# A change to a kernel

A Trainium2 kernel in Tile. Each change is traced through the code before it is run; then its result is given, and at the end why.

## The reference

~~~python
import jax, jax.numpy as jnp
from jax import lax
import numpy as np
D_MODEL = 1024
BATCH = 1
SEQ = 512
DEPTH = 2
POOL_WINDOWS = (2, 4, 8, 16)
POOL_GROUPS = len(POOL_WINDOWS)
POOL_GROUP_DIM = D_MODEL // 8
POOL_DIM = POOL_GROUPS * POOL_GROUP_DIM
POOL_WMAX = max(POOL_WINDOWS)
HEAD_DIM = 64
N_Q_HEADS = D_MODEL // 128
N_KV_HEADS = 2
GQA_GROUP = N_Q_HEADS // N_KV_HEADS
ATTN_DIM = N_Q_HEADS * HEAD_DIM
KV_DIM = N_KV_HEADS * HEAD_DIM
WINDOW = 128
BLOCK = 128
ROPE_THETA = 500000.0
ROT_DIM = HEAD_DIM // 4
N_BRANCHES = 2
IN_DIM = POOL_DIM + ATTN_DIM + 2 * KV_DIM + N_BRANCHES * D_MODEL
D_FF = 2816
EPS = 1e-6
kernel_name = "hybrid_pool_swa_macaron"
def rmsnorm(x, g):
    xf = x.astype(jnp.float32)
    y = xf * lax.rsqrt(jnp.mean(xf * xf, axis=-1, keepdims=True) + EPS)
    return (y * g.astype(jnp.float32)).astype(x.dtype)
def swiglu(h, w_gu, w_down):
    g, u = jnp.split(h @ w_gu, 2, axis=-1)
    return (jax.nn.silu(g) * u) @ w_down
def pool_mixer(u, w_grp, scale):
    B, S, _ = u.shape
    uf = u.astype(jnp.float32)
    c = jnp.cumsum(uf, axis=1)
    c_pad = jnp.pad(c, ((0, 0), (POOL_WMAX, 0), (0, 0)))
    t = jnp.arange(S)
    outs = []
    for g, w in enumerate(POOL_WINDOWS):
        lo, hi = g * POOL_GROUP_DIM, (g + 1) * POOL_GROUP_DIM
        win_sum = c[:, :, lo:hi] - c_pad[:, POOL_WMAX - w:POOL_WMAX - w + S, lo:hi]
        count = jnp.minimum(t + 1, w).astype(jnp.float32)[None, :, None]
        outs.append(win_sum / count - uf[:, :, lo:hi])
    d = jnp.stack(outs, axis=2).astype(u.dtype)
    y = jnp.einsum('bsgc,gcd->bsgd', d, w_grp).reshape(B, S, POOL_DIM)
    return y * scale
def partial_rope(x, cos, sin):
    half = ROT_DIM // 2
    x1 = x[..., :half].astype(jnp.float32)
    x2 = x[..., half:ROT_DIM].astype(jnp.float32)
    c = cos[None, :, None, :]
    s = sin[None, :, None, :]
    rot = jnp.concatenate([x1 * c - x2 * s, x2 * c + x1 * s], axis=-1).astype(x.dtype)
    return jnp.concatenate([rot, x[..., ROT_DIM:]], axis=-1)
def swa_sink_attention(q, k, v, sinks):
    B, S = q.shape[0], q.shape[1]
    nb = S // BLOCK
    qb = q.reshape(B, nb, BLOCK, N_KV_HEADS, GQA_GROUP, HEAD_DIM)
    def with_prev(t):
        tb = t.reshape(B, nb, BLOCK, N_KV_HEADS, HEAD_DIM)
        prev = jnp.pad(tb[:, :-1], ((0, 0), (1, 0), (0, 0), (0, 0), (0, 0)))
        return jnp.concatenate([prev, tb], axis=2)
    kb, vb = with_prev(k), with_prev(v)
    s = jnp.einsum('bnqhgd,bnkhd->bnhgqk', qb, kb).astype(jnp.float32) * (HEAD_DIM ** -0.5)
    qi = jnp.arange(BLOCK)[:, None]
    ki = jnp.arange(2 * BLOCK)[None, :]
    diff = qi + BLOCK - ki
    band = (diff >= 0) & (diff < WINDOW)
    valid = (jnp.arange(nb)[:, None, None] > 0) | (ki[None] >= BLOCK)
    mask = band[None] & valid
    s = jnp.where(mask[None, :, None, None], s, -jnp.inf)
    sink = sinks.astype(jnp.float32).reshape(1, 1, N_KV_HEADS, GQA_GROUP, 1, 1)
    m = jnp.maximum(jnp.max(s, axis=-1, keepdims=True), sink)
    p = jnp.exp(s - m)
    denom = jnp.sum(p, axis=-1, keepdims=True) + jnp.exp(sink - m)
    p = (p / denom).astype(v.dtype)
    o = jnp.einsum('bnhgqk,bnkhd->bnqhgd', p, vb)
    return o.reshape(B, S, ATTN_DIM)
def setup_inputs(seed: int = 0) -> dict:
    key = jax.random.key(seed)
    ks = jax.random.split(key, 17)
    f32 = jnp.float32
    def w(k, shape, fan_in):
        return jax.random.normal(k, shape, f32) * (fan_in ** -0.5)
    def gain(k, shape):
        return 1.0 + 0.05 * jax.random.normal(k, shape, f32)
    L = DEPTH
    return {
        "x": jax.random.normal(ks[0], (BATCH, SEQ, D_MODEL), f32),
        "ln_ffn1": gain(ks[1], (L, D_MODEL)),
        "w_ffn1_gu": w(ks[2], (L, D_MODEL, 2 * D_FF), D_MODEL),
        "w_ffn1_down": w(ks[3], (L, D_FF, D_MODEL), D_FF),
        "ln_mix": gain(ks[4], (L, D_MODEL)),
        "w_in": w(ks[5], (L, D_MODEL, IN_DIM), D_MODEL),
        "pool_w": w(ks[6], (L, POOL_GROUPS, POOL_GROUP_DIM, POOL_GROUP_DIM), POOL_GROUP_DIM),
        "pool_scale": 1.0 + 0.1 * jax.random.normal(ks[7], (L, POOL_DIM), f32),
        "w_pool_branch": w(ks[8], (L, POOL_DIM, D_MODEL), POOL_DIM),
        "q_norm": gain(ks[9], (L, HEAD_DIM)),
        "k_norm": gain(ks[10], (L, HEAD_DIM)),
        "sinks": 0.5 * jax.random.normal(ks[11], (L, N_Q_HEADS), f32),
        "w_attn_branch": w(ks[12], (L, ATTN_DIM, D_MODEL), ATTN_DIM),
        "w_out": w(ks[13], (L, D_MODEL, D_MODEL), D_MODEL),
        "ln_ffn2": gain(ks[14], (L, D_MODEL)),
        "w_ffn2_gu": w(ks[15], (L, D_MODEL, 2 * D_FF), D_MODEL),
        "w_ffn2_down": w(ks[16], (L, D_FF, D_MODEL), D_FF),
    }
def reference(x, ln_ffn1, w_ffn1_gu, w_ffn1_down, ln_mix, w_in, pool_w, pool_scale,
              w_pool_branch, q_norm, k_norm, sinks, w_attn_branch, w_out,
              ln_ffn2, w_ffn2_gu, w_ffn2_down):
    B, S, _ = x.shape
    pos = jnp.arange(S, dtype=jnp.float32)
    inv_freq = ROPE_THETA ** (-jnp.arange(0, ROT_DIM, 2, dtype=jnp.float32) / ROT_DIM)
    ang = pos[:, None] * inv_freq[None, :]
    cos, sin = jnp.cos(ang), jnp.sin(ang)
    splits = [POOL_DIM, POOL_DIM + ATTN_DIM, POOL_DIM + ATTN_DIM + KV_DIM,
              POOL_DIM + ATTN_DIM + 2 * KV_DIM]
    for l in range(DEPTH):
        x = x + 0.5 * swiglu(rmsnorm(x, ln_ffn1[l]), w_ffn1_gu[l], w_ffn1_down[l])
        h = rmsnorm(x, ln_mix[l])
        z = h @ w_in[l]
        u_pool, q, k, v, gate_logits = jnp.split(z, splits, axis=-1)
        a = pool_mixer(u_pool, pool_w[l], pool_scale[l]) @ w_pool_branch[l]
        q = rmsnorm(q.reshape(B, S, N_Q_HEADS, HEAD_DIM), q_norm[l])
        k = rmsnorm(k.reshape(B, S, N_KV_HEADS, HEAD_DIM), k_norm[l])
        v = v.reshape(B, S, N_KV_HEADS, HEAD_DIM)
        q = partial_rope(q, cos, sin)
        k = partial_rope(k, cos, sin)
        b = swa_sink_attention(q, k, v, sinks[l]) @ w_attn_branch[l]
        g_pool, g_attn = jnp.split(jax.nn.sigmoid(gate_logits), N_BRANCHES, axis=-1)
        x = x + (g_pool * a + g_attn * b) @ w_out[l]
        x = x + 0.5 * swiglu(rmsnorm(x, ln_ffn2[l]), w_ffn2_gu[l], w_ffn2_down[l])
    return x
_drawn_inputs = setup_inputs
def setup_inputs(seed=0):
    import zlib
    import numpy as np
    out = dict(_drawn_inputs(seed))
    spreads = {}
    factors = {'q_norm': 8.0, 'k_norm': 8.0, 'sinks': 49.945}
    for name, (base, spread) in spreads.items():
        noise = np.random.default_rng([zlib.crc32(name.encode()), seed]).standard_normal(out[name].shape)
        drawn = base * np.exp(spread * noise) if base else spread * noise
        out[name] = __import__('jax').numpy.asarray(drawn.astype(out[name].dtype))
    for name, factor in factors.items():
        out[name] = (out[name] * factor).astype(out[name].dtype)
    return out
~~~

## The kernel

This version passes the check below.

~~~python
import numpy as np
import concourse.bass as bass
import concourse.tile as tile
from concourse import mybir
from concourse._compat import with_exitstack
F32 = mybir.dt.float32
F32R = mybir.dt.float32r
I32 = mybir.dt.int32
AF = mybir.ActivationFunctionType
ALU = mybir.AluOpType
AX = mybir.AxisListType
PSUM = bass.MemoryType.PSUM
P = 128
L = 2
S = 512
D = 1024
KT = D // P
FF = 2816
HALF = 11
NH = 2
NB = S // P
HQ = 8
HKV = 2
G = 4
HD = 64
ROT = 16
EPS = 1e-6
WIN = (2, 4, 8, 16)
CH = 1024
DN = (6, 5)
NEG = -1e30
TB = 6
RING = 20
SPREAD = 2
NORMS = (0,)
HEADS = ((1, 3, 4), (1, 5, 6), (2, 7, 8), (3, 9, 10))
ATT = tuple(tuple(6 + 3 * n + d for d in (0, 1, 2, 4, 5, 6, 7)) for n in range(8))
POOL = ((-3, -3, -2, -2), (-2, -2, -1, -1), (17, 18, 20, 20), (23, 24, 26, 26))
C_ID = 0
C_LQ = C_ID + P
C_LT = C_LQ + P
C_UT = C_LT + P
C_COS = C_UT + P
C_SIN = C_COS + NB * ROT
C_WC = C_SIN + NB * ROT
C_N = C_WC + 4 * 16
def _consts():
    c = np.zeros((P, C_N), np.float32)
    i = np.arange(P)
    c[:, C_ID:C_ID + P] = np.eye(P)
    c[:, C_LQ:C_LQ + P] = i[None, :] <= i[:, None]
    c[:, C_LT:C_LT + P] = i[:, None] <= i[None, :]
    c[:, C_UT:C_UT + P] = i[:, None] > i[None, :]
    inv = np.float32(500000.0) ** (-np.arange(0, ROT, 2, dtype=np.float32) / np.float32(ROT))
    ang = np.arange(S, dtype=np.float32)[:, None] * inv[None, :].astype(np.float32)
    cos, sin = np.cos(ang).astype(np.float32), np.sin(ang).astype(np.float32)
    cc = np.concatenate([cos, cos], 1).reshape(NB, P, ROT).transpose(1, 0, 2)
    ss = np.concatenate([-sin, sin], 1).reshape(NB, P, ROT).transpose(1, 0, 2)
    c[:, C_COS:C_COS + NB * ROT] = cc.reshape(P, -1)
    c[:, C_SIN:C_SIN + NB * ROT] = ss.reshape(P, -1)
    for g, w in enumerate(WIN):
        t = np.arange(16)
        c[:, C_WC + g * 16:C_WC + (g + 1) * 16] = (w / np.minimum(t + 1, w))[None, :]
    return c
class InOrder:
    def __init__(self, tc, engine):
        self.tc, self.engine = tc, engine
    def __getattr__(self, name):
        call = getattr(self.engine, name)
        return lambda *args, **kw: self.tc.keep_in_program_order(call(*args, **kw))
class Engines:
    def __init__(self, tc):
        nc = tc.nc
        self.tensor, self.vector, self.scalar, self.gpsimd, self.sync = (
            InOrder(tc, e) for e in (nc.tensor, nc.vector, nc.scalar, nc.gpsimd, nc.sync)
        )
@with_exitstack
def trunk(ctx, tc, xT, consts, vecs, rows, w_gu, w_dn, w_qkv, w_u, w_pool, w_gate, w_br, w_out, out):
    nc = Engines(tc)
    pool = lambda name, bufs, **kw: ctx.enter_context(tc.tile_pool(name=name, bufs=bufs, **kw))
    cp, wp, xp = pool("cp", 1), pool("wp", 3), pool("xp", 1)
    tp, sp = pool("tp", TB), pool("sp", 2)
    ps, pa = pool("ps", 4, space=PSUM), pool("pa", 1, space=PSUM)
    cst = cp.tile([P, C_N], F32, name="cst")
    vec = cp.tile([P, L, 3 * KT + 4], F32, name="vec")
    row = cp.tile([P, L, 2 * HD + HQ], F32, name="row")
    ones = cp.tile([P, P], F32, name="ones")
    x = xp.tile([P, KT, S], F32, name="x")
    nc.scalar.dma_start(out=vec, in_=vecs)
    nc.gpsimd.dma_start(out=row, in_=rows.rearrange("l n -> (l n)").partition_broadcast(P))
    nc.gpsimd.memset(ones, 1.0)
    nc.scalar.activation(out=sp.tile([P, 1], F32, name="warm"), in_=ones[:, 0:1], func=AF.Silu)
    ident = cst[:, C_ID:C_ID + P]
    def bc(ap, n, where=1):
        return ap.unsqueeze(where).broadcast_to([*ap.shape[:where], n, *ap.shape[where:]])
    def temp(name, dt=F32):
        return tp.tile([P, S], dt, name=name, tag="t")
    def split(hi, lo, src, scale=None):
        if scale is None:
            nc.scalar.copy(out=hi, in_=src)
            nc.vector.tensor_tensor(out=lo, in0=src, in1=hi.bitcast(F32), op=ALU.subtract)
        else:
            nc.scalar.activation(out=hi, in_=src, func=AF.Copy, scale=scale)
            nc.vector.scalar_tensor_tensor(
                out=lo, in0=src, scalar=scale, in1=hi.bitcast(F32), op0=ALU.mult, op1=ALU.subtract
            )
    class Weights:
        def __init__(self):
            self.plan, self.raw, self.done, self.at = [], [], [], 0
            for l in range(L):
                for f in range(2):
                    if f == 1:
                        self.plan += [("u", w_u[l, i], CH) for i in range(2)]
                        self.plan += [("qkv", w_qkv[l, i], CH) for i in range(6)]
                        self.plan += [("u", w_u[l, i], CH) for i in range(2, 4)]
                        self.plan += [("gate", w_gate[l, i], CH) for i in range(2 * KT)]
                        self.plan += [("br", w_br[l, i], CH) for i in range(KT)]
                        self.plan += [("out", w_out[l, i], CH) for i in range(KT)]
                    for h in range(NH):
                        for i in range(h * HALF, (h + 1) * HALF):
                            self.plan += [("gu", w_gu[l, f, i, j], CH) for j in range(2)]
                        for m in range(KT):
                            a = 0
                            for n in DN:
                                self.plan.append(("dn", w_dn[l, f, h, m, :, a * P:(a + n) * P], n * P))
                                a += n
        def load(self):
            if len(self.raw) < len(self.plan):
                _, src, n = self.plan[len(self.raw)]
                self.raw.append(wp.tile([P, CH], F32, name="raw"))
                nc.sync.dma_start(out=self.raw[-1][:, :n], in_=src)
        def new(self):
            self.done.append((wp.tile([P, CH], F32R, name="wh"), wp.tile([P, CH], F32R, name="wl")))
            return self.done[-1]
        def prep(self):
            c = len(self.done)
            if c < len(self.plan):
                wh, wl = self.new()
                n = self.plan[c][2]
                split(wh[:, :n], wl[:, :n], self.raw[c][:, :n])
                self.raw[c] = None
                self.load()
        def take(self, kind):
            c = self.at
            self.at += 1
            assert self.plan[c][0] == kind
            return self.done[c]
    W = Weights()
    def term(pt, i, n, wh, wl, ah, al):
        nc.tensor.matmul(pt, wh, ah, start=i == 0, stop=False)
        nc.tensor.matmul(pt, wh, al, start=False, stop=False)
        nc.tensor.matmul(pt, wl, ah, start=False, stop=i == n - 1)
    def gemm(pt, terms, hooks={}):
        for i, t in enumerate(terms):
            if i in hooks:
                hooks[i]()
            term(pt, i, len(terms), *t)
    def pairs(w, acts, base=0):
        cols = [slice((base + k) * P, (base + k + 1) * P) for k in range(len(acts))]
        return [(w[0][:, c], w[1][:, c], *a) for c, a in zip(cols, acts)]
    def mm():
        return ps.tile([P, S], F32, name="mm")
    def rsqrt(y, v):
        t = sp.tile(list(v.shape), F32, name="rs_t%d" % v.shape[1])
        nc.vector.tensor_scalar(
            out=y.bitcast(I32), in0=v.bitcast(I32), scalar1=1, scalar2=None, op0=ALU.logical_shift_right
        )
        nc.vector.tensor_scalar(
            out=y.bitcast(I32), in0=y.bitcast(I32), scalar1=-1.0, scalar2=float(0x5F3759DF),
            op0=ALU.mult, op1=ALU.add,
        )
        for _ in range(3):
            nc.vector.tensor_tensor(out=t, in0=y, in1=y, op=ALU.mult)
            nc.vector.scalar_tensor_tensor(out=t, in0=t, scalar=-0.5, in1=v, op0=ALU.mult, op1=ALU.mult)
            nc.vector.scalar_tensor_tensor(out=y, in0=t, scalar=1.5, in1=y, op0=ALU.add, op1=ALU.mult)
    class Norm:
        def __init__(self, gain):
            self.gain = gain
            self.acc = None
        def split(self, k):
            if k == 0:
                self.h = xp.tile([P, KT, S], F32R, name="xgh")
                self.l = xp.tile([P, KT, S], F32R, name="xgl")
            split(self.h[:, k, :], self.l[:, k, :], x[:, k, :], scale=self.gain[:, k:k + 1])
        def square(self, k):
            if self.acc is None:
                self.acc = xp.tile([P, S], F32, name="ssq")
                nc.scalar.activation(out=self.acc, in_=x[:, k, :], func=AF.Square)
            else:
                sq = temp("sq")
                nc.scalar.activation(out=sq, in_=x[:, k, :], func=AF.Square)
                nc.vector.tensor_tensor(out=self.acc, in0=self.acc, in1=sq, op=ALU.add)
        def sums(self):
            pt = pa.tile([P, S], F32, name="pt_tp")
            for b in range(NB):
                nc.tensor.matmul(
                    pt[:, b:b + 1], self.acc[:, b * P:(b + 1) * P], ones[:, 0:1], start=True, stop=True
                )
            v = sp.tile([P, NB], F32, name="rs_v")
            nc.vector.tensor_scalar(
                out=v, in0=pt[:, :NB], scalar1=1.0 / D, scalar2=EPS, op0=ALU.mult, op1=ALU.add
            )
            self.rstd = xp.tile([P, NB], F32, name="rstd")
            rsqrt(self.rstd, v)
            self.diag = tp.tile([P, NB, P], F32, name="diag", tag="t")
            nc.vector.tensor_tensor(
                out=self.diag, in0=bc(ident, NB), in1=bc(self.rstd, P, 2), op=ALU.mult
            )
        def spread(self):
            pr = pa.tile([P, S], F32, name="pt_pv")
            nc.tensor.matmul(pr, ones, self.diag.rearrange("p b t -> p (b t)"), start=True, stop=True)
            self.R = xp.tile([P, S], F32, name="R")
            nc.scalar.copy(out=self.R, in_=pr)
        def terms(self, w):
            return pairs(w, [(self.h[:, k, :], self.l[:, k, :]) for k in range(KT)])
    @with_exitstack
    def ffn(ctx, nm, nxt, last):
        hp = ctx.enter_context(tc.tile_pool(name="hp", bufs=1))
        hid = {}
        def hidden(i, pg, pu):
            g, u = temp("g"), temp("u")
            nc.vector.tensor_tensor(out=g, in0=pg, in1=nm.R, op=ALU.mult)
            nc.scalar.activation(out=g, in_=g, func=AF.Silu)
            nc.vector.tensor_tensor(out=u, in0=pu, in1=nm.R, op=ALU.mult)
            nc.vector.tensor_tensor(out=u, in0=u, in1=g, op=ALU.mult)
            hid[i] = hp.tile([P, S], F32R, name=f"hh{i}"), hp.tile([P, S], F32R, name=f"hl{i}")
            split(*hid[i], u)
        for h in range(NH):
            for i in range(HALF):
                pts = mm(), mm()
                if nm is first and h == i == 0:
                    both = [nm.terms(W.take("gu")) for _ in range(2)]
                    for k in range(KT):
                        for pt, t in zip(pts, both):
                            term(pt, k, KT, *t[k])
                    for k in range(KT):
                        nm.square(k)
                    nm.sums()
                    W.prep()
                    late = pts
                elif h == i == 0:
                    gemm(pts[0], nm.terms(W.take("gu")))
                    nm.sums()
                    W.prep()
                    gemm(pts[1], nm.terms(W.take("gu")))
                    late = pts
                else:
                    spread = {}
                    if h == 0 and i == 1:
                        spread = {SPREAD: lambda: (nm.spread(), hidden(0, *late))}
                    gemm(pts[0], nm.terms(W.take("gu")), spread)
                    W.prep()
                    gemm(pts[1], nm.terms(W.take("gu")))
                    hidden(i, *pts)
                W.prep()
            for m in range(KT):
                pd = mm()
                a = 0
                for n in DN:
                    w = W.take("dn")
                    for k, t in enumerate(pairs(w, [hid[a + j] for j in range(n)])):
                        term(pd, a + k, HALF, *t)
                    a += n
                    if a < HALF:
                        W.prep()
                nc.vector.scalar_tensor_tensor(
                    out=x[:, m, :], in0=pd, scalar=0.5, in1=x[:, m, :], op0=ALU.mult, op1=ALU.add
                )
                if h == NH - 1:
                    if nxt is not None:
                        nxt.split(m)
                        nxt.square(m)
                    if last:
                        nc.sync.dma_start(out=out[m * P:(m + 1) * P, :], in_=x[:, m, :])
                W.prep()
    @with_exitstack
    def mix(ctx, l, nm, nxt):
        mp = ctx.enter_context(tc.tile_pool(name="mp", bufs=1))
        rp = ctx.enter_context(tc.tile_pool(name="rp", bufs=RING))
        gains = row[:, l, 0:HD], row[:, l, HD:2 * HD]
        sinks = row[:, l, 2 * HD:]
        qs = [rp.tile([P, HQ, HD], F32, name="q", tag="r") for _ in range(NB)]
        wph, wpl = (rp.tile([P, 4 * P], F32R, name=n, tag="r") for n in ("wph", "wpl"))
        us = [rp.tile([P, S], F32, name="u", tag="r") for _ in WIN]
        kv = mp.tile([P, NB, 4, HD], F32, name="kv")
        qT = mp.tile([P, G, S], F32, name="qT")
        kT = mp.tile([P, S], F32, name="kT")
        ph, pl, ah, al = (mp.tile([P, 4, S], F32R, name=n) for n in ("ph", "pl", "ah", "al"))
        nsink = sp.tile([P, HQ], F32, name="nsink")
        nc.vector.tensor_scalar(out=nsink, in0=sinks, scalar1=-1.0, scalar2=None, op0=ALU.mult)
        def pooled(i, pt):
            nc.vector.tensor_tensor(out=us[i], in0=pt, in1=nm.R, op=ALU.mult)
        def window(g):
            w, cur, step = WIN[g], us[g], 1
            while step < w:
                nx = temp("win")
                nc.vector.tensor_copy(out=nx[:, :step], in_=cur[:, :step])
                nc.vector.tensor_tensor(out=nx[:, step:], in0=cur[:, step:], in1=cur[:, :S - step], op=ALU.add)
                cur, step = nx, step * 2
            yield
            nc.vector.tensor_tensor(
                out=cur[:, 0:16], in0=cur[:, 0:16], in1=cst[:, C_WC + g * 16:C_WC + (g + 1) * 16], op=ALU.mult
            )
            d = temp("d")
            nc.vector.scalar_tensor_tensor(
                out=d, in0=cur, scalar=1.0 / w, in1=us[g], op0=ALU.mult, op1=ALU.subtract
            )
            dh, dl = temp("dh", F32R), temp("dl", F32R)
            split(dh, dl, d)
            yield
            pt = pa.tile([P, S], F32, name="pt_pv")
            gemm(pt, [(wph[:, g * P:(g + 1) * P], wpl[:, g * P:(g + 1) * P], dh, dl)])
            yield
            split(ph[:, g, :], pl[:, g, :], pt, scale=vec[:, l, 3 * KT + g:3 * KT + g + 1])
            yield
        def rotate(z, n, cos, sin):
            shape = [*z.shape[:-1], ROT]
            ra = sp.tile(shape, F32, name="ra", tag="ra")
            rb = sp.tile(shape, F32, name="rb", tag="rb")
            nc.vector.tensor_tensor(out=ra, in0=z[..., 0:ROT], in1=cos, op=ALU.mult)
            nc.vector.tensor_tensor(out=rb[..., 0:8], in0=z[..., 8:16], in1=sin[..., 0:8], op=ALU.mult)
            nc.vector.tensor_tensor(out=rb[..., 8:16], in0=z[..., 0:8], in1=sin[..., 8:16], op=ALU.mult)
            nc.vector.tensor_tensor(out=z[..., 0:ROT], in0=ra, in1=rb, op=ALU.add)
        rs = mp.tile([P, NB, HQ + HKV], F32, name="hrs")
        def norms():
            ss = sp.tile([P, NB, HQ + HKV], F32, name="hss")
            for b in range(NB):
                sq = tp.tile([P, HQ, HD], F32, name="hsq", tag="t")
                nc.scalar.activation(out=sq, in_=qs[b], func=AF.Square)
                nc.vector.tensor_reduce(out=ss[:, b, 0:HQ], in_=sq, axis=AX.X, op=ALU.add)
            sq = tp.tile([P, NB, HKV, HD], F32, name="hsq", tag="t")
            nc.scalar.activation(out=sq, in_=kv[:, :, 0:HKV, :], func=AF.Square)
            nc.vector.tensor_reduce(out=ss[:, :, HQ:], in_=sq, axis=AX.X, op=ALU.add)
            flat = ss.rearrange("p b h -> p (b h)")
            nc.vector.tensor_scalar(out=flat, in0=flat, scalar1=1.0 / HD, scalar2=EPS, op0=ALU.mult, op1=ALU.add)
            rsqrt(rs.rearrange("p b h -> p (b h)"), flat)
            z = kv[:, :, 0:HKV, :]
            nc.vector.tensor_tensor(out=z, in0=z, in1=bc(rs[:, :, HQ:], HD, 3), op=ALU.mult)
            nc.vector.tensor_tensor(out=z, in0=z, in1=bc(bc(gains[1], HKV), NB), op=ALU.mult)
            rotate(z, HKV, *(
                bc(cst[:, c:c + NB * ROT].rearrange("p (b d) -> p b d", b=NB), HKV, 2) for c in (C_COS, C_SIN)
            ))
            nc.vector.tensor_scalar(out=rs, in0=rs, scalar1=HD ** -0.5, scalar2=None, op0=ALU.mult)
            yield
        def heads(b):
            z = qs[b]
            nc.vector.tensor_tensor(out=z, in0=z, in1=bc(gains[0], HQ), op=ALU.mult)
            rotate(z, HQ, *(bc(cst[:, c + b * ROT:c + (b + 1) * ROT], HQ) for c in (C_COS, C_SIN)))
            yield
            sl = slice(b * P, (b + 1) * P)
            pt = pa.tile([P, S], F32, name="pt_tp")
            for j in range(G):
                nc.tensor.transpose(
                    pt[:, j * P:(j + 1) * P], z[:, 2 * j:2 * j + 2, :].rearrange("p h d -> p (h d)"), ident
                )
            pk = pa.tile([P, S], F32, name="pt_pv")
            nc.tensor.transpose(pk[:, :P], kv[:, b, 0:2, :].rearrange("p h d -> p (h d)"), ident)
            yield
            nc.scalar.copy(out=kT[:, sl], in_=pk[:, :P])
            nc.scalar.copy(out=qT[:, :, sl], in_=pt.rearrange("p (j t) -> p j t", j=G))
            yield
        def attend(b, h):
            pr = slice(h * HD, (h + 1) * HD)
            hs = slice(h * G, (h + 1) * G)
            lo = max(b * P - P, 0)
            sc = pa.tile([P, G, 2 * P], F32, name="sc")
            for j in range(G):
                nc.tensor.matmul(
                    sc[:, j, (0 if b else P):], qT[pr, j, b * P:(b + 1) * P], kT[pr, lo:(b + 1) * P],
                    start=True, stop=True,
                )
            s = sp.tile([P, G, P], F32, name="s")
            if b:
                nc.scalar.copy(out=s, in_=sc[:, :, 0:P])
            else:
                nc.gpsimd.memset(s, NEG)
            yield
            nc.vector.copy_predicated(
                out=s, mask=bc(cst[:, C_LQ:C_LQ + P].bitcast(I32), G), data=sc[:, :, P:]
            )
            m = sp.tile([P, G], F32, name="m")
            nc.vector.tensor_reduce(out=m, in_=s, axis=AX.X, op=ALU.max)
            nm_ = sp.tile([P, G], F32, name="nm")
            scale = rs[:, b, 0:HQ].rearrange("p (j h) -> p h j", h=HKV)[:, h, :]
            nc.vector.scalar_tensor_tensor(out=nm_, in0=m, scalar=-1.0, in1=scale, op0=ALU.mult, op1=ALU.mult)
            nc.vector.tensor_tensor(out=nm_, in0=nm_, in1=nsink[:, hs], op=ALU.min)
            es = sp.tile([P, G], F32, name="es")
            nc.vector.tensor_tensor(out=es, in0=nm_, in1=sinks[:, hs], op=ALU.add)
            den = sp.tile([P, G], F32, name="den")
            for j in range(G):
                nc.scalar.activation(
                    out=s[:, j, :], in_=s[:, j, :], func=AF.Exp, bias=nm_[:, j:j + 1], scale=scale[:, j:j + 1],
                    accum_out=den[:, j:j + 1],
                )
            nc.scalar.activation(out=es, in_=es, func=AF.Exp)
            yield
            nc.vector.tensor_tensor(out=den, in0=den, in1=es, op=ALU.add)
            nc.vector.reciprocal(out=den, in_=den)
            for j in range(G):
                nc.scalar.activation(out=s[:, j, :], in_=s[:, j, :], func=AF.Copy, scale=den[:, j:j + 1])
            yield
            pt = pa.tile([P, S], F32, name="pt_tp")
            for j in range(G):
                nc.tensor.transpose(pt[:, j * P:(j + 1) * P], s[:, j, :], ident)
            pt = pt.rearrange("p (j t) -> p j t", j=G)
            yield
            p1 = mp.tile([P, G, P], F32, name="p1")
            nc.vector.tensor_tensor(out=p1, in0=pt, in1=bc(cst[:, C_LT:C_LT + P], G), op=ALU.mult)
            if b:
                p0 = mp.tile([P, G, P], F32, name="p0")
                nc.vector.tensor_tensor(out=p0, in0=pt, in1=bc(cst[:, C_UT:C_UT + P], G), op=ALU.mult)
            yield
            pv = pa.tile([P, S], F32, name="pt_pv")
            if b:
                nc.tensor.matmul(
                    pv[pr, :], kv[:, b - 1, 2 + h, :], p0.rearrange("p j t -> p (j t)"), start=True, stop=False
                )
            nc.tensor.matmul(
                pv[pr, :], kv[:, b, 2 + h, :], p1.rearrange("p j t -> p (j t)"), start=b == 0, stop=True
            )
            yield
            sl = slice(b * P, (b + 1) * P)
            split(ah[pr, :, sl], al[pr, :, sl], pv[pr, :].rearrange("p (j t) -> p j t", j=G))
            yield
        work = [norms(), *(heads(b) for b in range(NB)), *(attend(n // HKV, n % HKV) for n in range(NB * HKV)),
                *(window(g) for g in range(len(WIN)))]
        beside = {}
        for g, at in zip(work, [NORMS, *HEADS, *ATT, *POOL]):
            for t in at:
                beside.setdefault(t, []).append(g)
        def side(t):
            for g in beside.pop(t, ()):
                next(g)
        def tile_of(kind, t, evac):
            pt = mm()
            gemm(pt, nm.terms(W.take(kind)), {KT // 2: lambda: side(2 * t)})
            evac(pt)
            W.prep()
            side(2 * t + 1)
        late = []
        for i in range(2):
            late.append(mm())
            gemm(late[i], nm.terms(W.take("u")))
            if i == 0:
                nm.sums()
            W.prep()
        for base, n in ((-1, 2), (0, 2), (4, 2)):
            sc = pa.tile([P, G, 2 * P], F32, name="sc")
            pts = mm()[:, :256], mm()[:, :256], sc[:, 0, :], sc[:, 2, :]
            for c in range(n):
                w = W.take("qkv")
                for b in range(NB):
                    for k in range(4):
                        kt, rows, cols = 4 * c + k, slice(b * P, (b + 1) * P), slice(k * 256, (k + 1) * 256)
                        term(pts[b], kt, KT, nm.h[:, kt, rows], nm.l[:, kt, rows], w[0][:, cols], w[1][:, cols])
                    if base < 0 and c == 0 and b == 1:
                        nm.spread()
                        for i in range(2):
                            pooled(i, late[i])
                if c == 0:
                    W.prep()
                if base < 0 and c == 0:
                    praw = temp("praw")
                    nc.sync.dma_start(out=praw, in_=w_pool[l])
            for b in range(NB):
                nc.scalar.activation(
                    out=(kv[:, b] if base < 0 else qs[b][:, base:base + 4, :]).rearrange("p h d -> p (h d)"),
                    in_=pts[b], func=AF.Copy, scale=nm.rstd[:, b:b + 1],
                )
            W.prep()
            if base < 0:
                split(wph, wpl, praw)
            side(base // 4 - 2)
        z = []
        for i in range(2):
            tile_of("u", i, lambda pt: pooled(2 + i, pt))
        for i in range(2 * KT):
            z.append(rp.tile([P, S], F32, name="z", tag="r"))
            tile_of(
                "gate", 2 + i, lambda pt: nc.vector.tensor_tensor(out=z[-1], in0=pt, in1=nm.R, op=ALU.mult)
            )
        assert not beside
        y = []
        for m in range(KT):
            w = W.take("br")
            pts = mm(), mm()
            for i, (th, tl) in enumerate(((ph, pl), (ah, al))):
                gemm(pts[i], pairs(w, [(th[:, k, :], tl[:, k, :]) for k in range(4)], 4 * i))
            for k in (2 * m, 2 * m + 1):
                nc.scalar.activation(out=z[k], in_=z[k], func=AF.Sigmoid)
            t0, t1 = temp("g"), temp("u")
            nc.vector.tensor_tensor(out=t0, in0=pts[0], in1=z[2 * m], op=ALU.mult)
            nc.vector.tensor_tensor(out=t1, in0=pts[1], in1=z[2 * m + 1], op=ALU.mult)
            nc.vector.tensor_tensor(out=t1, in0=t1, in1=t0, op=ALU.add)
            y.append((rp.tile([P, S], F32R, name="yh", tag="r"), rp.tile([P, S], F32R, name="yl", tag="r")))
            split(*y[-1], t1)
            W.prep()
        for m in range(KT):
            pt = mm()
            gemm(pt, pairs(W.take("out"), y))
            nc.vector.tensor_tensor(out=x[:, m, :], in0=pt, in1=x[:, m, :], op=ALU.add)
            nxt.split(m)
            nxt.square(m)
            W.prep()
    gain = lambda l, i: vec[:, l, i * KT:(i + 1) * KT]
    nm = first = Norm(gain(0, 0))
    raw = [wp.tile([P, CH], F32, name="raw") for _ in range(2)]
    W.raw += raw
    cut = lambda t, p: t[:, 2 * p * P:2 * (p + 1) * P]
    for k in range(KT):
        nc.sync.dma_start(out=x[:, k, :], in_=xT[k * P:(k + 1) * P, :])
        if k % 2 == 0:
            for c in range(2):
                nc.sync.dma_start(out=cut(raw[c], k // 2), in_=cut(W.plan[c][1], k // 2))
    W.load()
    nc.scalar.dma_start(out=cst, in_=consts)
    new = [W.new() for _ in range(2)]
    for k in range(KT):
        nm.split(k)
        if k % 2 == 0:
            for c in range(2):
                h_, l_, r_ = (cut(t, k // 2) for t in (*new[c], raw[c]))
                nc.vector.tensor_copy(out=h_, in_=r_)
                nc.vector.tensor_tensor(out=l_, in0=r_, in1=h_.bitcast(F32), op=ALU.subtract)
    W.load()
    W.load()
    W.prep()
    for l in range(L):
        nxt = Norm(gain(l, 1))
        ffn(nm, nxt, False)
        nm, nxt = nxt, Norm(gain(l, 2))
        mix(l, nm, nxt)
        nm, nxt = nxt, (Norm(gain(l + 1, 0)) if l + 1 < L else None)
        ffn(nm, nxt, l + 1 == L)
        nm = nxt
def _tiles(w):
    k, f = w.shape
    return w.reshape(k // P, P, f // P, P).transpose(2, 1, 0, 3)
def _pack(i):
    f32 = lambda a: np.asarray(a, dtype=np.float32)
    i = {k: f32(v) for k, v in i.items()}
    g = {}
    g["xT"] = np.ascontiguousarray(i["x"][0].T)
    g["consts"] = _consts()
    col = lambda v: v.reshape(-1, P).T
    g["vecs"] = np.ascontiguousarray(np.stack([
        np.concatenate([col(i["ln_ffn1"][l]), col(i["ln_mix"][l]), col(i["ln_ffn2"][l]), col(i["pool_scale"][l])], 1)
        for l in range(L)], 1))
    g["rows"] = np.stack([
        np.concatenate([i["q_norm"][l], i["k_norm"][l], i["sinks"][l]])
        for l in range(L)])
    gu, dn = [], []
    for l in range(L):
        for f in ("ffn1", "ffn2"):
            w = _tiles(i[f"w_{f}_gu"][l])
            n = FF // P
            gu.append(np.stack([w[:n], w[n:]], 1).reshape(n, 2, P, CH))
            d = _tiles(i[f"w_{f}_down"][l])
            dn.append(d.reshape(KT, P, NH, HALF * P).transpose(2, 0, 1, 3))
    g["w_gu"] = np.stack(gu).reshape(L, 2, FF // P, 2, P, CH)
    g["w_dn"] = np.stack(dn).reshape(L, 2, NH, KT, P, HALF * P)
    qkv, u, gate, br, wo = [], [], [], [], []
    for l in range(L):
        w = i["w_in"][l]
        wu, wq, wkv, wg = w[:, :512], w[:, 512:1024], w[:, 1024:1280], w[:, 1280:]
        wq = wq.reshape(D, HKV, G, HD).transpose(0, 2, 1, 3).reshape(D, 512)
        qkv.append(np.stack([
            a.reshape(2, 4, P, 256).transpose(0, 2, 1, 3).reshape(2, P, CH) for a in (wkv, wq[:, :256], wq[:, 256:])]).reshape(6, P, CH))
        u.append(_tiles(wu).reshape(4, P, CH))
        t = _tiles(wg).reshape(2, KT, P, D)
        gate.append(t.transpose(1, 0, 2, 3).reshape(2 * KT, P, CH))
        a = _tiles(i["w_pool_branch"][l]).reshape(KT, P, 512)
        b = i["w_attn_branch"][l].reshape(HKV, G, HD, D).transpose(1, 0, 2, 3).reshape(512, D)
        b = _tiles(b).reshape(KT, P, 512)
        br.append(np.concatenate([a, b], 2))
        wo.append(_tiles(i["w_out"][l]).reshape(KT, P, CH))
    g["w_qkv"], g["w_u"], g["w_gate"] = np.stack(qkv), np.stack(u), np.stack(gate)
    g["w_pool"] = i["pool_w"].transpose(0, 2, 1, 3).reshape(L, P, 4 * P)
    g["w_br"], g["w_out"] = np.stack(br), np.stack(wo)
    return {k: np.ascontiguousarray(v) for k, v in g.items()}
_ORDER = ["xT", "consts", "vecs", "rows", "w_gu", "w_dn", "w_qkv", "w_u", "w_pool", "w_gate", "w_br", "w_out"]
def kernel(**inputs):
    import concourse.bacc as bacc
    from concourse.bass_utils import run_bass_kernel_spmd
    arrays = _pack(inputs)
    nc = bacc.Bacc("TRN2", target_bir_lowering=False, num_devices=1)
    args = [
        nc.dram_tensor(f"in_{n}", arrays[n].shape, mybir.dt.from_np(arrays[n].dtype), kind="ExternalInput").ap()
        for n in _ORDER
    ]
    out = nc.dram_tensor("out_xT", (D, S), F32, kind="ExternalOutput").ap()
    with tile.TileContext(nc) as tc:
        trunk(tc, *args, out)
    r = run_bass_kernel_spmd(nc, [{f"in_{n}": arrays[n] for n in _ORDER}], core_ids=[0])
    return np.ascontiguousarray(r.results[0]["out_xT"].T)[None]
~~~

## The check

Each version is built for the chip and then run in the instruction-level simulator with its race detector on. The run must end, and the outputs must be finite and agree with the reference within bounds. A version can fail by a data race, a semaphore race, a deadlock, NaN or inf, wrong values, a read of memory that it has not written, or a refusal by the build. The simulator fills memory that was never written with NaN and refuses most reads of bytes that still belong to an earlier tile. Tile gives a tile its slot at its first write; tiles of one tag take their slots in the order in which the code first writes them, while other ready work may be reordered; a deadlock over slots is found when the kernel is built. The race detector takes semaphore waits and drains, with what follows from them, as order. Queue order serves between TensorE's matmuls and transposes, except in the row-tile case below; on another engine it does not order a compute instruction's write after an earlier compute instruction's read, whatever the distance. It also counts as data races, when nothing orders them, two engines on one PSUM bank and 32-partition quadrant, reads included; two matmuls from different row tiles of one tiling mode into one bank and quadrant; and two Pool instructions in which different Q7 cores both read or both write the same 16 partitions, the cores being counted from each operand's start partition. A wait on an engine's compute instruction covers its earlier compute instructions. Most reads of SBUF or PSUM bytes last written under another tensor's name are refused, padding included.

## Change 1, to the kernel above

~~~diff
--- before.py
+++ after.py
@@ -32,10 +32,11 @@
 TB = 6
 RING = 20
 SPREAD = 2
-NORMS = (0,)
-HEADS = ((1, 3, 4), (1, 5, 6), (2, 7, 8), (3, 9, 10))
-ATT = tuple(tuple(6 + 3 * n + d for d in (0, 1, 2, 4, 5, 6, 7)) for n in range(8))
-POOL = ((-3, -3, -2, -2), (-2, -2, -1, -1), (17, 18, 20, 20), (23, 24, 26, 26))
+NORMS = (1,)
+KEYS = (-3,)
+HEADS = ((0, 1, 1), (0, 2, 2), (3, 5, 5), (4, 6, 6))
+ATT = tuple(tuple(4 + 3 * n + d for d in (0, 1, 2, 4, 5, 7, 8)) for n in range(8))
+POOL = ((-3, -3, -2, -2), (-2, -2, -1, -1), (13, 14, 16, 16), (19, 20, 22, 22))
 C_ID = 0
 C_LQ = C_ID + P
 C_LT = C_LQ + P
@@ -321,25 +322,33 @@
             nc.vector.tensor_tensor(out=rb[..., 0:8], in0=z[..., 8:16], in1=sin[..., 0:8], op=ALU.mult)
             nc.vector.tensor_tensor(out=rb[..., 8:16], in0=z[..., 0:8], in1=sin[..., 8:16], op=ALU.mult)
             nc.vector.tensor_tensor(out=z[..., 0:ROT], in0=ra, in1=rb, op=ALU.add)
-        rs = mp.tile([P, NB, HQ + HKV], F32, name="hrs")
-        def norms():
-            ss = sp.tile([P, NB, HQ + HKV], F32, name="hss")
-            for b in range(NB):
-                sq = tp.tile([P, HQ, HD], F32, name="hsq", tag="t")
-                nc.scalar.activation(out=sq, in_=qs[b], func=AF.Square)
-                nc.vector.tensor_reduce(out=ss[:, b, 0:HQ], in_=sq, axis=AX.X, op=ALU.add)
-            sq = tp.tile([P, NB, HKV, HD], F32, name="hsq", tag="t")
-            nc.scalar.activation(out=sq, in_=kv[:, :, 0:HKV, :], func=AF.Square)
-            nc.vector.tensor_reduce(out=ss[:, :, HQ:], in_=sq, axis=AX.X, op=ALU.add)
+        rs = mp.tile([P, NB, HQ], F32, name="hrs")
+        def rms(r, zs):
+            ss = sp.tile(list(r.shape), F32, name=f"hss{r.shape[2]}")
+            for i, z in enumerate(zs):
+                sq = temp("hsq").rearrange("p (h d) -> p h d", d=HD)
+                nc.scalar.activation(
+                    out=sq.rearrange("p (b h) d -> p b h d", b=NB) if len(zs) == 1 else sq, in_=z, func=AF.Square
+                )
+                n = NB // len(zs)
+                nc.vector.tensor_reduce(
+                    out=ss[:, i * n:(i + 1) * n, :].rearrange("p b h -> p (b h)"), in_=sq, axis=AX.X, op=ALU.add
+                )
             flat = ss.rearrange("p b h -> p (b h)")
             nc.vector.tensor_scalar(out=flat, in0=flat, scalar1=1.0 / HD, scalar2=EPS, op0=ALU.mult, op1=ALU.add)
-            rsqrt(rs.rearrange("p b h -> p (b h)"), flat)
+            rsqrt(r.rearrange("p b h -> p (b h)"), flat)
+        def keys():
             z = kv[:, :, 0:HKV, :]
-            nc.vector.tensor_tensor(out=z, in0=z, in1=bc(rs[:, :, HQ:], HD, 3), op=ALU.mult)
+            rk = sp.tile([P, NB, HKV], F32, name="hrk")
+            rms(rk, [z])
+            nc.vector.tensor_tensor(out=z, in0=z, in1=bc(rk, HD, 3), op=ALU.mult)
             nc.vector.tensor_tensor(out=z, in0=z, in1=bc(bc(gains[1], HKV), NB), op=ALU.mult)
             rotate(z, HKV, *(
                 bc(cst[:, c:c + NB * ROT].rearrange("p (b d) -> p b d", b=NB), HKV, 2) for c in (C_COS, C_SIN)
             ))
+            yield
+        def norms():
+            rms(rs, qs)
             nc.vector.tensor_scalar(out=rs, in0=rs, scalar1=HD ** -0.5, scalar2=None, op0=ALU.mult)
             yield
         def heads(b):
@@ -422,10 +431,10 @@
             sl = slice(b * P, (b + 1) * P)
             split(ah[pr, :, sl], al[pr, :, sl], pv[pr, :].rearrange("p (j t) -> p j t", j=G))
             yield
-        work = [norms(), *(heads(b) for b in range(NB)), *(attend(n // HKV, n % HKV) for n in range(NB * HKV)),
+        work = [keys(), *(heads(b) for b in range(NB)), norms(), *(attend(n // HKV, n % HKV) for n in range(NB * HKV)),
                 *(window(g) for g in range(len(WIN)))]
         beside = {}
-        for g, at in zip(work, [NORMS, *HEADS, *ATT, *POOL]):
+        for g, at in zip(work, [KEYS, *HEADS, NORMS, *ATT, *POOL]):
             for t in at:
                 beside.setdefault(t, []).append(g)
         def side(t):
~~~

### Trace

1. Hunks in order.
   - Constants: `NORMS` moves from (0,) to (1,). `KEYS = (-3,)` is new. `HEADS` starts at 0, 0, 3, 4. `ATT` starts at 4 with its last deltas at 7 and 8. Windows 2 and 3 move to 13..16 and 19..22.
   - Second hunk: `rs` shrinks to [P, 4, 8]. `rms(r, zs)` is new, with sp tiles `hss8`, `hss2`, `rs_t32` and `rs_t8`, plus `hrk`. `hsq` now comes from `temp`. `keys()` takes over the k part and `norms()` keeps the q part.
   - Third hunk: `work` and the zip list place `keys()` first and `norms()` after the four heads.

2. Do the work list and times pair up? `work` is keys, heads 0..3, norms, attend 0..7, window 0..3. The times are KEYS, HEADS (4), NORMS, ATT (8), POOL (4). Both have 18 entries in the same order. Yields are 1 for keys, 3 for heads, 1 for norms, 7 for attend and 4 for window, matching the tuple lengths. The last attend time is 4 + 21 + 8 = 33. The gate loop runs t = 2..17, so side runs up to 35, and `assert not beside` holds.

3. Shapes in `rms`, keys case: `zs` has length 1 and `temp("hsq")` is [P, 512] viewed as [P, 8, 64]. The activation output view is [P, 4, 2, 64] and the input `kv[:, :, 0:HKV, :]` is [P, 4, 2, 64]. With n = 4, the reduce output `ss[:, 0:4, :]` flattens to [P, 8], against [P, 8, 64] reduced over X. Query case: n = 1, `ss[:, i:i+1, :]` flattens to [P, 8], and the source is `qs[i]` at [P, 8, 64]. In `rms`, `rsqrt` names its temp by `v.shape[1]`, 8 or 32, so none of these tags mixes shapes. `rk` broadcasts [P, 4, 2] to [P, 4, 2, 64]. All operands are fp32 in SBUF, which VectorE and ScalarE may access.

4. Are the keys ready at -3? The base = -1 pass gives `side(-1 // 4 - 2)` = side(-3), after the four evacuations `kv[:, b]` and the split of `praw`. All of `kv` is written, so keys reads defined bytes. The k statistic is taken on raw k, then rstd, gain and rotation are applied: the reference order. Head transposes of `kv` come at side 1 or later.

5. Space is tight enough to total, per partition.
   - cp: 2816 + 224 + 1088 + 512 = 4640.
   - tp: 12288. wp: 36864.
   - xp: 16384 + 32768 + 4096 + 32 = 53280.
   - rp: 40960. mp: 4096 + 8192 + 2048 + 32768 + 4096 = 51200, plus `hrs`.
   - sp: about 7300.

   The old total is about 206.7 KB against about 212,800 bytes, leaving roughly 6.1 KB. The new small tiles add 704 bytes where 640 stood, and `hrs` loses 32. Net growth is 32 bytes, which fits.

6. Single-slot PSUM tags. Attend n writes `pt_tp` at 8+3n and reads it at 9+3n. It writes `pt_pv` at 11+3n and reads it at 12+3n. Heads use both tags within one side call, at 1, 2, 5 and 6, before attend 0 needs `pt_tp` at 8. Windows write and read `pt_pv` inside side(16) and side(22). Attend holds it at 14-15, 17-18, 20-21 and 23-24, so neither window falls inside a holding. `sc` is written at 4+3n, last read at 5+3n, and next written at 7+3n. No slot cycle appears.

7. SBUF lifetimes. `s` has two slots and lives from 4+3n to the transpose at 8+3n. The third user arrives at 10+3n, after that read. `p1` is written at 9+3n, read at 11+3n, and rewritten at 12+3n. Ring "r" holds 10 tiles before z. z[10] is first written in tile 12, between sides 24 and 25, and the oldest q tile had its last reader at side 1. z[14] and z[15] take `wph` and `wpl`, last read at side 22. Tag "t": norms uses four transient `hsq` tiles, and window 2 carries d, dh, dl past no other claimant. These close.

8. Attend needs its blocks. Attend 0 at side 4 reads block 0 of `qT`/`kT`, written at side 1. Attend 2 at side 10 reads block 1, written at side 2. Attend 4 at 16 and 6 at 22 read blocks finished at 5 and 6. `rs` is first used at side 5, after norms at side 1. These order correctly.

9. Does `norms()` still see raw q? Tile u 0 calls `side(0)` at its k = 4 hook and `side(1)` at the end.
   - Side(0) holds heads(0) and heads(1), first stage: `nc.vector.tensor_tensor(out=z, in0=z, in1=bc(gains[0], HQ), op=ALU.mult)` with `z = qs[b]`, then `rotate`. Both write `qs[0]` and `qs[1]` in place.
   - Side(1) runs heads(0) stages 2 and 3, then `norms()`, whose `rms(rs, qs)` squares `qs[0..3]`.
   - heads(2) and heads(3) start at sides 3 and 4, after norms.

   So blocks 0 and 1 give a statistic over gain × q, while blocks 2 and 3 give it over q. Before the change, norms ran at 0 and every head at 1 or later.

10. Could the gain be harmless? The rotation preserves the sum of squares, but the gain does not. `q_norm` is multiplied by 8.0 around a base near 1, so the mean square for blocks 0 and 1 grows about 64 times. `rs` then falls to about one eighth. `qT` still carries gain × q, and `attend` applies `scale = rs[:, b, ...]`, so scores in blocks 0 and 1 are about one eighth of the reference. With both gains near 8, correct scores have a spread near 64, against sinks near 25. The wrong ones spread near 8, so sinks with positive values swallow rows that should attend, and many other rows spread their weight. Those are order-one changes in the attention output for tokens 0..255, in both layers.

11. Does anything earlier become a race or NaN? Tile records the write of `qs[0]` followed by the ScalarE read as a true dependency, so the access is ordered, only in the wrong order of meaning. The row maximum includes the sink through `ALU.min` on the negated values with the same `scale`, so exponents stay at or below 0 and everything is finite.

12. Weighing: shapes, slots, space and PSUM holdings close. The certain fault, on every schedule, is that the q statistic of blocks 0 and 1 is taken after the gain of about 8 has been applied in place. The forecast is a complete, finite run whose values differ from the reference well beyond tolerance.

Verdict before the run: it gives wrong values (chance of passing: 3 in 100).

### Result

The version gave wrong values.

~~~text
output 0 (1, 512, 1024): relative error 3.033e-01 (under 2e-2 is asked for); farthest at (0, 44, 279): -0.37097859382629395 for -3.552259683609009
~~~

## Trying a fix

Step 9 found it: `norms()` squares `qs[0]` and `qs[1]` after side 0 applied the gain. The message's 3.033e-01 against 2e-2, farthest at (0, 44, 279), fits: token 44 is in block 0. Side -1 follows the last q evacuation and precedes every head.

~~~diff
--- before.py
+++ after.py
@@ -33,5 +33,5 @@
 RING = 20
 SPREAD = 2
-NORMS = (1,)
+NORMS = (-1,)
 KEYS = (-3,)
 HEADS = ((0, 1, 1), (0, 2, 2), (3, 5, 5), (4, 6, 6))
~~~

At side -1 all of `qs` is written and still raw, so all four blocks get the reference statistic. The new risk is tag "t": window 1 holds `dh` and `dl` from side -2 until its matmul, which now follows the four `hsq` tiles. Two held plus four fit `TB = 6`, and in turn the four take slots whose readers came earlier. No PSUM or space is added, and `rs` waits until side 5. Chance of passing: 93 in 100.

The patched version passed the check.

The run confirms that `NORMS = (-1,)` restores the values, and that the tag "t" order it makes builds and runs; the patched version was not run on a chip. It cures the fault. It gives up the place of `norms()` at side 1, but keeps `KEYS`, `HEADS`, `ATT` and `POOL`. By the order of the code `NORMS = (0,)` would also give the right statistic, with `norms()` put before the heads in `work` and in the zip list; that form was not run.

## Why change 1 failed

A statistic must read its source on the side that the reference gives of every stage that rewrites it in place in a way that changes the statistic; here the gain does, and the rotation does not. The reference takes q's mean square inside `rmsnorm`, before the gain is applied. In the passing kernel before this change, `NORMS = (0,)` with heads from 1 protected these lines. A chip would be harmed too: the code itself orders the in-place write before the squaring.

The trace in hindsight. The forecast was right. Step 9 decided it, and step 10 gave the size.

Step 7 has a false detail: "window 2 carries d, dh, dl past no other claimant". `d` is last read by `split(dh, dl, d)` before the yield at 14, so only `dh` and `dl` are carried to 16; the conclusion stands. Step 7 also pairs the tiles of ring "r" by their `tile()` calls. A slot is given at the first write, and the first writes come in the order `us[0]`, `us[1]`, `wph`, `wpl`, the four q tiles, `us[2]`, `us[3]`, so it does not follow that z[14] and z[15] take `wph` and `wpl`. All ten tiles have their last reader by side 22, before z[10] is written after side 24, so that conclusion stands too.

The side numbers of steps 2, 6 and 8 recount correctly. The finite result supports step 11. The failing run and the patched version both built and ran to the end, which supports the slot and space findings.

To carry over. When a schedule table moves a statistic or the stages beside it, list every in-place writer of its source and check that each one that would change the statistic stands on the side of it that the reference gives; here the gain must come after it, at a later side or later within the same one. Tile orders conflicting accesses as the code issues them, so where the bytes are already written and the values stay finite, a swapped meaning shows only as wrong values.
